# Hybrid block of SSD scan, stick-breaking attention and gated output projections

A Trainium2 kernel in Tile, and a series of changes to it. Each change is traced through the code, then its result is given.

The kernel splits projection operands into float32r high and low parts and forms each projection on TensorE from three products; `unit` computes two projections for two token blocks with seven block products that accumulate in PSUM. An SSD scan follows, then an attention loop over `steps`, in which `fill` draws matmuls from the generators `fill_y` and `fill_o` between attention work. Generators yield after each matmul, `tick` counts these yields, and `later` queues loads, splits and transposes for a given tick, so the ticks fix where such work stands in the traced code. `chain` keeps all TensorE work in traced order, `act` and `dve` do the same for some ScalarE and VectorE work inside `chain_pairs`, and Tile derives the waits from the traced reads and writes of each tile. SBUF operands share sixteen tags `h0` to `h15`, which later phases take over from earlier ones.

## The inputs

The reference program's inputs, by name, type and shape:

~~~text
x: float32 [1, 2048, 1024]
norm_pre: float32 [1, 1024]
w_in: float32 [1, 1024, 8720]
b_gate: float32 [1, 2048]
conv_w: float32 [1, 4, 1536]
conv_b: float32 [1, 1536]
dt_bias: float32 [1, 16]
a_log: float32 [1, 16]
d_skip: float32 [1, 16]
ssd_norm: float32 [1, 1024]
w_ssd_proj: float32 [1, 1024, 1024]
w_sb_proj: float32 [1, 1024, 1024]
w_out: float32 [1, 1024, 1024]
norm_post: float32 [1, 1024]
~~~

## The kernel

This version passes the check below. Parts that the changes do not touch are left out, as marked.

~~~python
import heapq
from contextlib import ExitStack
import concourse.bass as bass
import concourse.tile as tile
from concourse import mybir
from concourse._compat import with_exitstack
from concourse.masks import make_identity
F32 = mybir.dt.float32
F32R = mybir.dt.float32r
BF16 = mybir.dt.bfloat16
I32 = mybir.dt.int32
AF = mybir.ActivationFunctionType
ALU = mybir.AluOpType
PSUM = bass.MemoryType.PSUM
DRAM = bass.MemoryType.DRAM
P = 128
D = 1024
KT = D // P
TB = 512
HEADS = 16
HD = 64
EPS = 1e-6
WARM = 24
FW = (1.0, 1.0, 1.2, 1.2, 0.6)
COL_Z = 0
COL_X = 1024
COL_B = 2048
COL_C = 2304
COL_DT = 2560
COL_Q = 2576
COL_K = 3600
COL_V = 4624
COL_ZSB = 5648
COL_G = 6672
ROW_NP = 0
ROW_BG = 8
ROW_CW = 24
ROW_CB = 72
ROW_SN = 84
NROW = 92
@with_exitstack
def hybrid_kernel(ctx, tc, x, norm_pre, w_in, b_gate, conv_w, conv_b, dt_bias, a_log, d_skip,
                  ssd_norm, w_ssd_proj, w_sb_proj, w_out, norm_post, out, dbg=None):
    nc = tc.nc
    L = x.shape[1]
    NTB = L // TB
    NCH = L // P
    CPB = TB // P
# ... lines 49 to 51 left out
    def after(i, first):
        tc.add_manual_dep(
            i.ins, first.ins.name,
            mybir.DependencyInfo(mybir.DependencyClass.NoSync, mybir.DependencyReason.DATA),
            reason="order on one engine")
    def chain(i):
        if last_pe[0] is not None:
            after(i, last_pe[0])
        last_pe[0] = i
    def matmul(*a, **k):
        chain(nc.tensor.matmul(*a, **k))
    def transpose(*a):
        chain(nc.tensor.transpose(*a))
    def opened(*a, **k):
        cm = tc.tile_pool(*a, **k)
        return cm.__enter__(), lambda: cm.__exit__(None, None, None)
    cst = ctx.enter_context(tc.tile_pool(name="cst", bufs=1))
    drp = ctx.enter_context(tc.tile_pool(name="drp", bufs=1, space=DRAM))
    pp, close_pp = opened(name="pp", bufs=2, space=PSUM)
    ident = cst.tile([P, P], F32, name="ident")
    make_identity(nc, ident)
    tri = cst.tile([P, P], F32, name="tri")
# ... lines 74 to 76 left out
    ones = cst.tile([P, P], F32, name="ones")
    nc.vector.memset(ones, 1.0)
    pv = cst.tile([P, NROW], F32, name="pv")
    dsk = cst.tile([P, HEADS // 2], F32, name="dsk")
# ... lines 81 to 89 left out
    kst = [drp.tile([P, L], F32, name=f"kst{h}") for h in range(HEADS)]
    qst = [drp.tile([P, L], F32, name=f"qst{h}") for h in range(HEADS)]
    vst = [drp.tile([P, 4, NCH, HD], F32, name=f"vst{i}") for i in range(HEADS // 4)]
    csd = drp.tile([HEADS, L], F32, name="csd")
    hst = [drp.tile([P, KT, TB], F32, name=f"hst{t}") for t in range(NTB)]
    ytd = [drp.tile([D, TB], F32, name=f"ytd{t}") for t in range(NTB)]
    otd = [drp.tile([D, TB], F32, name=f"otd{t}") for t in range(NTB)]
    zsd = [drp.tile([D, TB], F32, name=f"zsd{t}") for t in range(NTB)]
    gtd = [drp.tile([2 * D, TB], F32, name=f"gtd{t}") for t in range(NTB)]
    prd = [drp.tile([D, TB], F32, name=f"prd{t}") for t in range(NTB)]
    KH = KT // 2
    hp, close_hp = opened(name="hp", bufs=1)
    def slot(i, dtype, name):
        return hp.tile([P, KH, TB], dtype, name=name, tag=f"h{i}", bufs=1)
    class Halves:
        def __init__(self, *parts):
            self.parts = parts
        def __getitem__(self, ix):
            p, k, c = ix
            return self.parts[k // KH][p, k % KH, c]
    hh, hl = {}, {}
    fixed = {"on": False}
    def act(i):
        if fixed["on"]:
            if "act" in fixed:
                after(i, fixed["act"])
            fixed["act"] = i
        return i
    def dve(i):
        if fixed["on"]:
            if "dve" in fixed:
                after(i, fixed["dve"])
            fixed["dve"] = i
        return i
    def free_order():
        fixed.clear()
        fixed["on"] = False
    def split(src, h, l, eng=None):
        act(nc.scalar.copy(h, src))
        i = (eng or nc.vector).tensor_tensor(l, src, h.bitcast(F32), op=ALU.subtract)
        if eng is None:
            dve(i)
    def product(ps, w, sh, sl):
        hi, lo = w
        for k in range(KT):
            wh, wl = hi[k // KH][:, k % KH, :], lo[k // KH][:, k % KH, :]
            matmul(ps, wh, sh[:, k, :], start=(k == 0), stop=False)
            yield
            matmul(ps, wh, sl[:, k, :], start=False, stop=False)
            yield
            matmul(ps, wl, sh[:, k, :], start=False, stop=(k == KT - 1))
            yield
    def proj(w, tb, done):
        ps = pp.tile([P, TB], F32, name="proj", tag="pp")
        yield from product(ps, w, hh[tb], hl[tb])
        done(ps)
    clock = [0, 0]
    events = []
    def later(delay, fn):
        clock[1] += 1
        heapq.heappush(events, (clock[0] + delay, clock[1], fn))
    def tick():
        clock[0] += 1
        while events and events[0][0] <= clock[0]:
            heapq.heappop(events)[2]()
    def run(gen):
        for _ in gen:
            tick()
    def flush():
        while events:
            heapq.heappop(events)[2]()
    def stage_qk(i, tb, hlt):
        c0 = COL_DT + i * P
        r = max(0, COL_Q - c0)
        while r < P:
            ch = c0 + r - COL_Q
            dst, ch = (qst, ch) if ch < D else (kst, ch - D)
            head, d0 = ch // HD, ch % HD
            n = min(HD - d0, P - r)
            dr = dst[head].rearrange("(s d) t -> d s t", s=2)
            nc.sync.dma_start(dr[d0:d0 + n, :, tb * TB:(tb + 1) * TB], hlt[r:r + n].bitcast(F32))
            r += n
    scn, close_scn = opened(name="sc", bufs=1)
    dtn = scn.tile([P, HEADS, NCH], F32, name="dtn")
    csn = scn.tile([P, HEADS, NCH], F32, name="csn")
    dec = scn.tile([P, HEADS, NCH], F32, name="dec")
    el = scn.tile([P, HEADS, NCH], F32, name="el")
# ... lines 177 to 179 left out
    WCOL = 272
    NRING = 8
    def ring_w(tag, bufs, dtype, cols):
        t = ws.tile([P, 2 * WCOL], dtype, name=tag, tag=tag, bufs=bufs)
        return t[:, :KH * P].rearrange("p (k c) -> p k c", c=P) if cols == P else \
            t[:, :2 * cols].rearrange("p (k c) -> p k c", c=cols)
    def load_w(half, col0):
        raw = ring_w("raw", 5, F32, P)
        nc.sync.dma_start(raw, w_in[half * KH * P:(half + 1) * KH * P, col0:col0 + P].rearrange("(k p) c -> p k c", p=P))
        return raw
    def split_w(raw, cols=P, eng=None):
        hi, lo = ring_w("whi", NRING, F32R, cols), ring_w("wlo", NRING, F32R, cols)
        split(raw, hi, lo, eng)
        return hi, lo
    def prep_n(col0, eng=None):
        pairs = [split_w(load_w(half, col0), eng=eng) for half in range(2)]
        return [p[0] for p in pairs], [p[1] for p in pairs]
    def piece2():
        return s1.tile([P, TB], F32, name="pc", tag="pc", bufs=8)
    def done_qk(i, tb):
        def done(ps):
            hlt = s1.tile([P, 2, TB], F32R, name="hlt", tag="hlt", bufs=3)
            act(nc.scalar.copy(hlt[:, 0, :], ps))
            dve(nc.vector.tensor_sub(hlt[:, 1, :], ps, hlt[:, 0, :].bitcast(F32)))
            stage_qk(i, tb, hlt)
        return done
    def done_z(j, tb, new=None):
        def done(ps):
            z = (new or piece2)()
            act(nc.scalar.activation(z, ps, AF.Sigmoid))
            dve(nc.vector.tensor_mul(z, z, ps))
            nc.sync.dma_start(zsd[tb][j * P:(j + 1) * P, :], z)
        return done
    def done_g(j, tb, new=None):
        def done(ps):
            z = (new or piece2)()
            act(nc.scalar.activation(z, ps, AF.Sigmoid, bias=pv[:, ROW_BG + j:ROW_BG + j + 1]))
            nc.sync.dma_start(gtd[tb][j * P:(j + 1) * P, :], z)
        return done
    TS = 8
    nat = {}
    def nat_slots(p):
        for t in range(2):
            tb = 2 * p + t
            his = [slot(4 * t + 2 * half, F32R, "nh") for half in range(2)]
            los = [slot(4 * t + 2 * half + 1, F32R, "nl") for half in range(2)]
            hh[tb], hl[tb] = Halves(*his), Halves(*los)
            for half in range(2):
                nat[half, t] = his[half], los[half]
    def load_x(p, t):
        ts = []
        for i in range(2):
            two = slot(TS + 2 * t + i, F32, "xs").rearrange("p k c -> p (k c)").rearrange("p (i d) -> p i d", d=D)
            for c in range(2):
                r0 = ((2 * p + t) * CPB + 2 * i + c) * P
                nc.sync.dma_start(two[:, c, :], x[r0:r0 + P, :])
                ts.append(two[:, c, :])
        return ts
    lead_in = []
    def normalize(xs, junk, first=False):
        for c0 in range(0, CPB, 2):
            ss, v, r, t = (s1.tile([P, 2], F32, name=n, tag=n, bufs=4) for n in ("ss", "v", "r", "t"))
# ... lines 242 to 253 left out
    def turn(tb, xs, k, direct):
        ps = sp1.tile([P, TB], F32, name="xtp", tag="x", bufs=2)
# ... lines 256 to 269 left out
    def sum_slots():
        for n in range(4):
            tops[n] = slot(TS + (2 * n + 4) % 8, F32R, "th"), slot(TS + (2 * n + 5) % 8, F32R, "tl")
    def sums(p, k):
        b11, b12, b21, b22 = (piece2() for _ in range(4))
        for b, t, half in ((b12, 1, 0), (b11, 0, 0), (b22, 1, 1), (b21, 0, 1)):
            nc.sync.dma_start(b, hst[2 * p + t][:, half * KH + k, :])
        nc.gpsimd.tensor_tensor(b11, b12, b11, op=ALU.subtract)
        nc.vector.tensor_tensor(b12, b22, b12, op=ALU.subtract)
        nc.gpsimd.tensor_tensor(b22, b22, b11, op=ALU.subtract)
        nc.gpsimd.tensor_tensor(b21, b21, b22, op=ALU.subtract)
        for n, b in enumerate((b11, b22, b12, b21)):
            split(b, tops[n][0][:, k, :], tops[n][1][:, k, :])
    def nat_load(p, t, half, k):
        b = piece2()
        nc.sync.dma_start(b, hst[2 * p + t][:, half * KH + k, :])
        split(b, nat[half, t][0][:, k, :], nat[half, t][1][:, k, :])
    ORDER = (1, 5, 6, 2, 7, 4, 3)
    MOVING = {1: lambda: nat[0, 0], 2: lambda: nat[1, 0], 3: lambda: nat[1, 1], 4: lambda: tops[3],
              5: lambda: tops[0], 6: lambda: tops[1], 7: lambda: tops[2]}
    class Weights:
        def __init__(self, c1, c2):
            self.cols, self.ops, self.src = (c1, c2), {}, None
        def load(self):
            c1, c2 = self.cols
            self.raw = [load_w(0, c1), load_w(0, c2), load_w(1, c2), load_w(1, c1)]
        def step(self, i):
            if i == 0:
                a11, a21, a22, a12 = self.raw
                s = [ring_w("sum", 4, F32, P) for _ in range(4)]
                nc.gpsimd.tensor_tensor(s[0], a21, a22, op=ALU.add)
                nc.gpsimd.tensor_tensor(s[1], s[0], a11, op=ALU.subtract)
                nc.gpsimd.tensor_tensor(s[2], a11, a21, op=ALU.subtract)
                nc.gpsimd.tensor_tensor(s[3], a12, s[1], op=ALU.subtract)
                self.src = {1: a11, 2: a12, 3: s[3], 4: a22, 5: s[0], 6: s[1], 7: s[2]}
            n = ORDER[i]
            self.ops[n] = split_w(self.src[n])
    def unit(w, dones, nxt, nxt2, first=False):
        a = sp1.tile([P, TB], F32, name="qa", tag="sa")
        c = sp1.tile([P, TB], F32, name="qc", tag="sc")
        d = sp1.tile([P, TB], F32, name="qd", tag="sd")
        def prod(n, bank, ks, start=False):
            whi, wlo = w.ops[n]
            bh, bl = MOVING[n]()
            for k in ks:
                for u, m in ((whi, bh), (whi, bl), (wlo, bh)):
                    matmul(bank, u[:, k, :], m[:, k, :], start=(start and k == ks[0] and m is bh and u is whi),
                           stop=(k == ks[-1] and u is wlo), skip_group_check=True)
                    yield
        def pre(i):
            if nxt is not None:
                nxt.step(i)
        al, lo2, hi2 = range(KH), range(0, KH // 2), range(KH // 2, KH)
        def copied():
            t = piece2()
            act(nc.scalar.copy(t, a))
            return t
        if first:
            yield from prod(5, c, al, True)
        yield from prod(1, a, al, True)
        p1 = copied()
        pre(0)
        if not first:
            yield from prod(5, c, al, True)
        yield from prod(6, a, al)
        u2 = copied()
        pre(1)
        yield from prod(2, d, lo2, True)
        yield from prod(7, a, al)
        u3 = copied()
        pre(2)
        yield from prod(2, d, hi2)
        dve(nc.vector.tensor_add(u3, u3, c))
        dve(nc.vector.tensor_add(p1, p1, d))
        dones[0, 0](p1)
        pre(3)
        yield from prod(4, a, al)
        dones[1, 0](a)
        pre(4)
        pre(5)
        dones[1, 1](u3)
        pre(6)
        yield from prod(3, c, al)
        if nxt2 is not None:
            nxt2.load()
        dve(nc.vector.tensor_add(u2, u2, c))
        dones[0, 1](u2)
    dps = sp1.tile([P, NCH, HEADS], F32, name="dps", tag="dps")
    def per_head(t):
        return t.unsqueeze(2).to_broadcast([P, HEADS, NCH])
    def done_dt(tb):
        stage = done_qk(0, tb)
        def done(ps):
            dtr = s1.tile([HEADS, TB], F32, name="dtr", tag="dtr", bufs=1)
            dve(nc.vector.tensor_copy(dtr, ps[:HEADS]))
            stage(ps)
            def tr():
                for c in range(CPB):
                    transpose(dps[:, tb * CPB + c, :], dtr[:, c * P:(c + 1) * P], ident[:HEADS, :HEADS])
            later(12, tr)
        return done
    def target(i, tb):
        kind, j = i
        return {"q": done_qk, "z": done_z, "g": done_g, "d": lambda j, tb: done_dt(tb)}[kind](j, tb)
    def col(i):
        kind, j = i
        return {"q": COL_DT, "d": COL_DT, "z": COL_ZSB, "g": COL_G}[kind] + j * P
    tiles = [("q", i) for i in range(2, 16)] + [("z", j) for j in range(1, 8)] + [("g", j) for j in range(1, 16)]
    pairs = [(tiles[i], tiles[i + 1]) for i in range(0, len(tiles), 2)]
    VW = 256
    vch = [(COL_V - 16, 16 + VW)] + [(COL_V + i * VW, VW) for i in range(1, 4)]
    kn = s1.tile([P, NCH, 16], F32, name="kn")
    def prep_v(i):
        c0, cw = vch[i]
        vh, vl = [], []
        for k in range(0, KT, 2):
            raw = ring_w("raw", 5, F32, cw)
            nc.sync.dma_start(raw, w_in[k * P:(k + 2) * P, c0:c0 + cw].rearrange("(k p) c -> p k c", p=P))
            h, l = split_w(raw, cw)
            vh += [h[:, 0, :], h[:, 1, :]]
            vl += [l[:, 0, :], l[:, 1, :]]
        return vh, vl
    def unit_v(i, c, wv):
        c0, cw = vch[i]
        vh, vl = wv
        off = cw - VW
        tb, o = c // CPB, (c % CPB) * P
        ps = sp1.tile([P, TB], F32, name="vps", tag=("sa", "sc", "sd")[c % 3])
        for k in range(KT):
            xh, xl = hh[tb][:, k, o:o + P], hl[tb][:, k, o:o + P]
            matmul(ps[:, :cw], xh, vh[k], start=(k == 0), stop=False)
            yield
            matmul(ps[:, :cw], xh, vl[k], start=False, stop=False)
            yield
            matmul(ps[:, :cw], xl, vh[k], start=False, stop=(k == KT - 1))
            yield
        if off:
            nc.vector.tensor_copy(kn[:, c, :], ps[:, :16])
        v = s1.tile([P, 4, HD], F32, name="vt", tag="vt", bufs=2)
        nc.scalar.copy(v, ps[:, off:cw].rearrange("p (h d) -> p h d", d=HD))
        nc.sync.dma_start(vst[i][:, :, c, :], v)
    def last_k():
        knf = kn.rearrange("p c d -> p (c d)")
        kd = kst[HEADS - 1].rearrange("(s d) t -> d s t", s=2)
        for r0 in range(0, NCH * 16, P):
            n = min(P, NCH * 16 - r0)
            tp = pp.tile([P, TB], F32, name="ktp", tag="pp")
            transpose(tp[:n, :P], knf[:, r0:r0 + n], ident)
            kt = s1.tile([P, 2, P], F32R, name="kt", tag="kt", bufs=1)
# ... lines 419 to 423 left out
    bias = scn.tile([P, HEADS], F32, name="bias")
    arow = scn.tile([P, HEADS], F32, name="arow")
# ... lines 426 to 444 left out
    HC = HEADS * NCH
    csf = csn.rearrange("p h c -> p (h c)")
    def cumulate(adt):
        adf = adt.rearrange("p h c -> p (h c)")
        csp = sp1.tile([P, TB], F32, name="csp", tag="x", bufs=2)
        matmul(csp[:, :HC], tri, adf, start=True, stop=True)
        ttp = sp1.tile([P, TB], F32, name="ttp", tag="x", bufs=2)
# ... lines 452 to 457 left out
    def cumulated():
        csv = csd.rearrange("h (c t) -> (h c) t", t=P)
        for r0 in range(0, HC, P):
            n = min(P, HC - r0)
            tp = sp1.tile([P, TB], F32, name="cstp", tag="x", bufs=2)
# ... lines 463 to 468 left out
    pvr = s1.tile([NROW, P], F32, name="pvr", bufs=1)
# ... lines 470 to 474 left out
    warm = sp1.tile([P, TB], F32, name="warm", tag="x", bufs=2)
# ... lines 476 to 481 left out
    pvp = pp.tile([P, TB], F32, name="pvp", tag="pp")
# ... lines 483 to 485 left out
    dsk_r = scn.tile([P, HEADS], F32, name="dsk_r")
# ... lines 487 to 509 left out
    later(4, sum_slots)
    for k in range(KH):
        later(5 + 40 * k, lambda k=k: sums(0, k))
    W = [Weights(col(p), col(q)) for p, q in pairs]
    later(96, W[0].load)
    for i in range(4):
        later(100 + 20 * i, lambda i=i: W[0].step(i))
    for c in range(2 * CPB):
        run(unit_v(0, c, wv))
    flush()
    for i in range(4, 7):
        W[0].step(i)
    def chain_pairs(p, work, first):
        work[1][1].load()
        fixed["on"] = True
        for i, ((m1, m2), w) in enumerate(work):
            dones = {(0, 0): target(m1, 2 * p), (0, 1): target(m1, 2 * p + 1),
                     (1, 0): target(m2, 2 * p), (1, 1): target(m2, 2 * p + 1)}
            run(unit(w, dones, *(work[i + n][1] if i + n < len(work) else None for n in (1, 2)), first and i == 0))
        free_order()
    chain_pairs(0, list(zip(pairs, W)), False)
    wv = prep_v(1)
    xs = [load_x(1, 0), load_x(1, 1)]
    junk = slot(TS + 7, F32, "junk").rearrange("p k c -> p (k c)")
    later(96, lambda: normalize(xs[0], junk))
    later(190, lambda: normalize(xs[1], junk))
    for k in range(KT):
        later(150 + 10 * k, lambda k=k: turn(2, xs[0], k, False))
        later(240 + 8 * k, lambda k=k: turn(3, xs[1], k, False))
    later(320, sum_slots)
    for k in range(KH):
        later(345 + 45 * k, lambda k=k: sums(1, k))
    PB = [(("d", 0), ("q", 1))] + pairs
    W = [Weights(col(p), col(q)) for p, q in PB]
    done_v = 0
    for i in range(1, 4):
        for c in range(2 * CPB):
            if c == 2 and i + 1 < 4:
                nxt = prep_v(i + 1)
            if i == 3 and c == 1:
                W[0].load()
                for j in range(4):
                    later(20 + 30 * j, lambda j=j: W[0].step(j))
            run(unit_v(i, c, wv))
        wv = nxt
    flush()
    for j in range(4, 7):
        W[0].step(j)
    nat_slots(1)
    for half, t, t0, gap in ((0, 0, 1, 3), (1, 0, 14, 4), (1, 1, 32, 6), (0, 1, 90, 20)):
        for k in range(KH):
            later(t0 + gap * k, lambda half=half, t=t, k=k: nat_load(1, t, half, k))
    chain_pairs(1, list(zip(PB, W)), True)
    wv = prep_v(0)
    bh = {}
    for t in range(2):
        bh[t] = [(slot(TS + 4 * t + 2 * half, F32R, "nh"), slot(TS + 4 * t + 2 * half + 1, F32R, "nl"))
                 for half in range(2) if (t, half) != (1, 1)]
    room = slot(TS + 7, F32, "room")
    def back(t, half, k):
        b = piece2()
        nc.sync.dma_start(b, hst[t][:, half * KH + k, :])
        split(b, bh[t][half][0][:, k, :], bh[t][half][1][:, k, :])
    box = {}
    later(4, lambda: box.update(adt=softplus(room)))
    later(150, lambda: cumulate(box["adt"]))
    later(200, cumulated)
    def last_back():
        bh[1].append((slot(TS + 6, F32R, "nh"), slot(TS + 7, F32R, "nl")))
# ... lines 579 to 599 left out
    WA = 4
    gz, close_gz = opened(name="gz", bufs=2)
    def prep_w(pool, bufs, src, col0, eng=None):
        hi, lo = [], []
        for half in range(2):
            raw = pool.tile([P, KH, P], F32, name="wraw", tag="wraw", bufs=2)
            nc.sync.dma_start(
                raw, src[half * KH * P:(half + 1) * KH * P, col0:col0 + P].rearrange("(k p) c -> p k c", p=P))
            h = pool.tile([P, KH, P], F32R, name="whi", tag="whi", bufs=bufs)
            nc.scalar.copy(h, raw)
            l = pool.tile([P, KH, P], F32R, name="wlo", tag="wlo", bufs=bufs)
            (eng or nc.vector).tensor_tensor(l, raw, h.bitcast(F32), op=ALU.subtract)
            hi.append(h)
            lo.append(l)
        return hi, lo
    def prep_a(col0, eng=None):
        return prep_w(wa, WA, w_in, col0, eng)
    def zb():
        return gz.tile([P, TB], F32, name="zb", tag="gz", bufs=2)
# ... lines 619 to 621 left out
    def chunked(t):
        return t.rearrange("p (c q) -> p c q", q=P)
    halo = {}
    def conv(ps, tb, ct, tag, bufs):
        xp = sa.tile([P, TB + 4], F32, name="xp", tag="xp", bufs=2)
# ... lines 627 to 632 left out
        acc = sa.tile([P, TB], F32, name="acc", tag="acc", bufs=1)
# ... lines 634 to 639 left out
        o = sa.tile([P, TB], F32, name=tag, tag=tag, bufs=bufs)
# ... lines 641 to 643 left out
    ZB = 3
    state = {}
    def tr4(dst, src):
        for c in range(CPB):
            transpose(dst[:, c * P:(c + 1) * P], src[:, c * P:(c + 1) * P], ident)
    def ssd(j, tb, xT, z, bn, sc, cT):
# ... lines 650 to 652 left out
        def tok(t):
            return t[:, hs, cs].rearrange("p h c -> p c h").unsqueeze(3).to_broadcast([P, CPB, 2, HD])
        def heads(t):
            return t.rearrange("p (c h d) -> p c h d", h=2, d=HD)
        def natural():
            ps = sp.tile([P, TB], F32, name="xnp", tag="tr", bufs=2)
            tr4(ps, xT)
            xd = box["xd"] = sa.tile([P, TB], F32, name="xd", tag="xd", bufs=2)
            nc.vector.tensor_tensor(heads(xd), heads(ps), tok(dtn), op=ALU.mult)
            xe = box["xe"] = sa.tile([P, TB], F32, name="xe", tag="xe", bufs=1)
            nc.gpsimd.tensor_tensor(heads(xe), heads(xd), tok(dec), op=ALU.mult)
        def decays():
            box["at"], box["ce"] = [], []
            for h in range(2):
                hd = 2 * j + h
                cb = sa.tile([P, TB], F32, name="csb", tag="csb", bufs=2)
                nc.sync.dma_start(cb, csd[hd:hd + 1, tb * TB:(tb + 1) * TB].to_broadcast([P, TB]))
                dl = sa.tile([P, TB], F32, name="dl", tag="dl", bufs=2)
# ... lines 671 to 680 left out
        def states():
            xe = box["xe"]
            stp = sp.tile([P, TB], F32, name="stp", tag="st", bufs=2)
# ... lines 684 to 686 left out
            S = box["S"] = sa.tile([P, CPB + 1, P], F32, name="S", tag="S", bufs=2)
# ... lines 688 to 698 left out
        def output(c0, c1):
            if c0 == 0:
                box["yp"] = sp.tile([P, TB], F32, name="yp", tag="y", bufs=2)
# ... lines 702 to 721 left out
    for g in range(2):
        bT, bn, sc, cT = [], [], [], []
        wc = prep_a(COL_C + g * P)
        def done_b(tb):
            def done(ps):
                b = conv(ps, tb, 8 + g, "bT", NTB)
                bT.append(b)
                def nat():
                    pt = sp.tile([P, TB], F32, name="bnp", tag="tr", bufs=2)
                    tr4(pt, b)
                    n = sa.tile([P, TB], F32, name="bn", tag="bn", bufs=NTB)
                    nc.scalar.copy(n, pt)
                    bn.append(n)
                later(40, nat)
            return done
        def done_c(tb):
            def done(ps):
                cc = conv(ps, tb, 10 + g, "cT", NTB)
                cT.append(cc)
                def scores():
                    pt = sp.tile([P, TB], F32, name="scp", tag="tr", bufs=2)
                    b = bT[tb]
                    for c in range(CPB):
                        cols = slice(c * P, (c + 1) * P)
                        matmul(pt[:, cols], b[:, cols], cc[:, cols], start=True, stop=True)
                    nc.vector.tensor_tensor(chunked(b), chunked(pt), tri.unsqueeze(1).to_broadcast([P, CPB, P]),
                                            op=ALU.mult)
                    sc.append(b)
                later(40, scores)
# ... lines 751 to 758 left out
        for j in range(4 * g, 4 * g + 4):
            for tb in range(NTB):
                zt = []
                def done_zs(ps):
                    z = sa.tile([P, TB], F32, name="zs", tag="zs", bufs=ZB)
                    nc.scalar.activation(z, ps, AF.Sigmoid)
                    nc.vector.tensor_mul(z, z, ps)
                    zt.append(z)
                def done_x(ps):
                    xT = conv(ps, tb, j, "xT", 3)
                    ssd(j, tb, xT, zt[0], bn, sc, cT)
                run(proj(wz, tb, done_zs))
                if tb == NTB - 1:
                    if j % 4 < 3:
                        wz = prep_a(COL_Z + (j + 1) * P)
                    elif g == 0:
                        wb = prep_a(COL_B + P)
                    else:
                        wz = prep_a(COL_ZSB)
                run(proj(wx, tb, done_x))
                if tb == NTB - 1 and j % 4 < 3:
                    wx = prep_a(COL_X + (j + 1) * P)
    wg = prep_a(COL_G)
    for tb in range(2):
        run(proj(wz, tb, done_z(0, tb, zb)))
        run(proj(wg, tb, done_g(0, tb, zb)))
    flush()
    close_sp()
    close_sa()
    ab, close_ab = opened(name="ab", bufs=1)
    ap, close_ap = opened(name="ap", bufs=1, space=PSUM)
    def pc():
        return ab.tile([P, TB], F32, name="pc", tag="pc", bufs=4)
    TBO = list(reversed(range(NTB)))
    Y0 = {0: 12, 1: 0}
    yops = {}
    box_y = {"n": 0}
    yparts = [None] * 4
    def ypart(n):
        i = n % 16
        if yparts[i // 4] is None:
            yparts[i // 4] = slot(8 + i // 4, F32, "yp")
        return yparts[i // 4][:, i % 4, :]
    def ypc():
        box_y["n"] += 1
        return ypart(box_y["n"] - 1)
    def y_prep(it, t0):
        tb = TBO[it]
        o = Y0[it % 2]
        box = {}
        raws = [[None] * 4, [None] * 4]
        def ops():
            box["h"] = Halves(slot(o, F32R, "yh"), slot(o + 1, F32R, "yh"))
            box["l"] = Halves(slot(o + 2, F32R, "yl"), slot(o + 3, F32R, "yl"))
            yops[tb] = box["h"], box["l"]
        def load(g):
            for k in range(4):
                raws[g][k] = ypc()
                nc.sync.dma_start(raws[g][k], ytd[tb][(4 * g + k) * P:(4 * g + k + 1) * P, :])
            box["s", g] = [ypc(), ypc()]
        def square(g, k):
            s0, s1 = box["s", g]
            nc.scalar.square(s0, raws[g][k])
            if k:
                nc.gpsimd.tensor_tensor(s0, s0, s1, op=ALU.add)
            box["s", g] = [s1, s0]
        def sums(g):
            acc = box["s", g][1]
            sps = pp.tile([P, TB], F32, name="sps", tag="pp")
            for c in range(CPB):
                matmul(sps[:, c:c + 1], acc[:, c * P:(c + 1) * P], ones[:, 0:1], start=True, stop=True)
            v, r, t = (ab.tile([P, CPB], F32, name=n, tag=n, bufs=1) for n in ("yv", "yr", "yt"))
            nc.vector.tensor_scalar(v, sps[:, :CPB], 1.0 / 512, EPS, op0=ALU.mult, op1=ALU.add)
            with tc.high_priority():
                newton_rsqrt(v, r, t)
            box["r", g] = r
        def spread(g):
            rb = pp.tile([P, TB], F32, name="rb", tag="pp")
            r = box["r", g]
            for c in range(CPB):
                matmul(rb[:, c * P:(c + 1) * P], r[:, c:c + 1].to_broadcast([P, P]), ident, start=True, stop=True)
            for k in range(4):
                kt = 4 * g + k
                nc.vector.scalar_tensor_tensor(raws[g][k], raws[g][k], pv[:, ROW_SN + kt:ROW_SN + kt + 1], rb,
                                               op0=ALU.mult, op1=ALU.mult)
        def put(g, k):
            split(raws[g][k], box["h"][:, 4 * g + k, :], box["l"][:, 4 * g + k, :])
        later(t0, ops)
        for g in range(2):
            later(t0 + 1 + g, lambda g=g: load(g))
            for k in range(4):
                later(t0 + 22 + 4 * (4 * g + k), lambda g=g, k=k: square(g, k))
                later(t0 + 104 + 4 * (4 * g + k), lambda g=g, k=k: put(g, k))
            later(t0 + 62 + 16 * g, lambda g=g: sums(g))
            later(t0 + 84 + 16 * g, lambda g=g: spread(g))
    def fill_y():
        units = [(tb, dt) for tb in TBO for dt in range(KT)]
        w = prep_w(wa, WA, w_ssd, 0)
        for n, (tb, dt) in enumerate(units):
            if dt == 0 and n // KT + 1 < NTB:
                y_prep(n // KT + 1, 12)
            nw = prep_w(wa, WA, w_ssd, units[n + 1][1] * P) if n + 1 < len(units) else None
            ps = pp.tile([P, TB], F32, name="proj", tag="pp")
            yield from product(ps, w, *yops[tb])
            w = nw
            gt = pc()
            nc.sync.dma_start(gt, gtd[tb][dt * P:(dt + 1) * P, :])
            nc.vector.tensor_mul(gt, gt, ps)
            nc.sync.dma_start(prd[tb][dt * P:(dt + 1) * P, :], gt)
# ... lines 868 to 871 left out
    def o_slots():
        oops["h"] = Halves(slot(4, F32R, "oh"), slot(5, F32R, "oh"))
        oops["l"] = Halves(slot(6, F32R, "ol"), slot(7, F32R, "ol"))
    def put_o(tb, k):
        o = pc()
        nc.sync.dma_start(o, otd[tb][k * P:(k + 1) * P, :])
        split(o, oops["h"][:, k, :], oops["l"][:, k, :])
    def head_done(h, qs):
        if h % 2 == 0:
            return
        if o_state["tb"] == qs:
            if h == 1:
                o_slots()
            later(8, lambda: put_o(qs, h // 2))
        else:
            done_heads.append((qs, h // 2))
# ... lines 888 to 897 left out
    def load_wo():
        s = [slot((12 + i) % 16, F32R, "wo").rearrange("p k c -> p (k c)").rearrange("p (i d) -> p i d", d=D)
             for i in range(8)]
        for k in range(KT):
            wo[k] = s[k // 2][:, k % 2, :], s[4 + k // 2][:, k % 2, :]
            def half(k, n):
                ns = slice(n * TB, (n + 1) * TB)
                raw = pc()
                nc.sync.dma_start(raw, w_o[k * P:(k + 1) * P, ns])
                split(raw, wo[k][0][:, ns], wo[k][1][:, ns])
            for n in range(2):
                later(4 + 10 * (2 * k + n), lambda k=k, n=n: half(k, n))
    npb = ab.tile([P, D], F32, name="npb")
    def fill_o(tb):
        if not wo:
            load_wo()
            nc.sync.dma_start(npb, norm_post.to_broadcast([P, D]))
        mh = Halves(slot(8, F32R, "mh"), slot(9, F32R, "mh"))
        ml = Halves(slot(10, F32R, "ml"), slot(11, F32R, "ml"))
        w = prep_w(wa, WA, w_sb, 0)
        for dt in range(KT):
            nw = prep_w(wa, WA, w_sb, (dt + 1) * P) if dt + 1 < KT else None
            ps = pp.tile([P, TB], F32, name="proj", tag="pp")
            gt, part = pc(), pc()
            nc.sync.dma_start(gt, gtd[tb][D + dt * P:D + (dt + 1) * P, :])
            nc.sync.dma_start(part, prd[tb][dt * P:(dt + 1) * P, :])
            yield from product(ps, w, oops["h"], oops["l"])
            w = nw
            nc.vector.tensor_mul(gt, gt, ps)
            nc.vector.tensor_add(gt, gt, part)
            split(gt, mh[:, dt, :], ml[:, dt, :])
        o_next(tb - 1)
        for c in range(CPB):
            cs = slice(c * P, (c + 1) * P)
            r0 = (tb * CPB + c) * P
            ss = ab.tile([P, 2], F32, name="ss", tag="ss", bufs=2)
            ots = []
            for n in range(2):
                ns = slice(n * TB, (n + 1) * TB)
                ps = pp.tile([P, TB], F32, name="outp", tag="pp")
                for k in range(KT):
                    woh, wol = wo[k]
                    matmul(ps, mh[:, k, cs], woh[:, ns], start=(k == 0), stop=False)
                    yield
                    matmul(ps, mh[:, k, cs], wol[:, ns], start=False, stop=False)
                    yield
                    matmul(ps, ml[:, k, cs], woh[:, ns], start=False, stop=(k == KT - 1))
                    yield
                ot = pc()
                nc.scalar.activation(ot, ps, AF.Square, accum_out=ss[:, n:n + 1])
                nc.vector.tensor_mul(ot, ps, npb[:, ns])
                ots.append(ot)
            v, r, t = (ab.tile([P, 1], F32, name=n, tag=n, bufs=2) for n in ("v1", "r1", "t1"))
            with tc.high_priority():
                nc.vector.tensor_add(v, ss[:, 0:1], ss[:, 1:2])
                nc.vector.tensor_scalar(v, v, 1.0 / D, EPS, op0=ALU.mult, op1=ALU.add)
                newton_rsqrt(v, r, t)
            for n in range(2):
                ns = slice(n * TB, (n + 1) * TB)
                xt = pc()
                nc.sync.dma_start(xt, x[r0:r0 + P, ns])
                nc.vector.scalar_tensor_tensor(xt, ots[n], r, xt, op0=ALU.mult, op1=ALU.add)
                nc.sync.dma_start(out[r0:r0 + P, ns], xt)
    steps = [(h, qs, kc) for qs in TBO for h in range(HEADS) for kc in reversed(range(qs + 1))]
    first_step = {qs: min(i for i, s in enumerate(steps) if s[1] == qs) for qs in TBO}
    LAG = 2
    KEEP = 96
    NF = len(FW)
    plan = []
    bounds = [1] + [first_step[qs] + LAG for qs in TBO[1:]] + [len(steps)]
    sizes = [NTB * KT * 24] + [2 * KT * 24] * (NTB - 1)
    gens = [fill_y()] + [fill_o(tb) for tb in TBO]
    for i in range(len(bounds) - 1):
        plan.append([bounds[i], bounds[i + 1], sizes[i] - (KEEP if i == len(bounds) - 2 else 0)])
    fills = {"i": 0, "left": plan[0][2], "pos": NF * (plan[0][1] - plan[0][0]), "acc": 0.0}
    def fill(s, i):
        f = fills
        if s < plan[0][0]:
            for _ in range(8):
                tick()
            return
        if f["i"] + 1 < len(plan) and s >= plan[f["i"] + 1][0]:
            for _ in gens[0]:
                tick()
            gens.pop(0)
            f["i"] += 1
            lo, hi, n = plan[f["i"]]
            f.update(left=n, pos=NF * (hi - lo), acc=0.0)
        if f["pos"] <= 0:
            return
        f["acc"] += f["left"] / f["pos"] * FW[i]
        f["pos"] -= 1
        while f["acc"] >= 1.0 and f["left"] > 0:
            f["acc"] -= 1.0
            f["left"] -= 1
            if next(gens[0], 0) == 0:
                f["left"] = 0
                break
            tick()
    kts, vts, qts, pos, carry, wts, tws = {}, {}, {}, {}, {}, {}, {}
    def attn_load(s):
        if s >= len(steps):
            return
        h, qs, kc = steps[s]
        if (h, qs) not in qts:
            qa = ab.tile([P, TB], F32R, name="qa", tag="qa", bufs=2)
            qb = ab.tile([P, TB], F32R, name="qb", tag="qb", bufs=2)
            cols = slice(qs * TB, (qs + 1) * TB)
            nc.sync.dma_start(qa.bitcast(F32), qst[h][:, cols])
            nc.sync.dma_start(qb[0:HD].bitcast(F32), qst[h][HD:P, cols])
            nc.sync.dma_start(qb[HD:P].bitcast(F32), qst[h][0:HD, cols])
            qts[h, qs] = qa, qb
        k = ab.tile([P, TB], F32R, name="kt", tag="kt", bufs=3)
        nc.sync.dma_start(k.bitcast(F32), kst[h][:, kc * TB:(kc + 1) * TB])
        v = ab.tile([P, CPB, HD], F32, name="vt", tag="vt", bufs=4)
        nc.sync.dma_start(v, vst[h // 4][:, h % 4, kc * CPB:(kc + 1) * CPB, :])
        kts[s], vts[s] = k, v
    def attn_qk(s, i):
        if s >= len(steps):
            return
        h, qs, kc = steps[s]
        diag = kc == qs
        W = (i + 1) * P if diag else TB
        qa, qb = qts[h, qs]
        k = kts[s]
        qc = slice(i * P, (i + 1) * P)
        lg = ap.tile([P, TB], F32, name="lg", tag="lg", bufs=2)
        matmul(lg[:, :W], qa[:, qc], k[:, :W], start=True, stop=False)
        matmul(lg[:, :W], qb[:, qc], k[:, :W], start=False, stop=True)
        t = ab.tile([P, TB + 1], F32, name="tc", tag="tc", bufs=4)
        nc.gpsimd.memset(t[:, W:W + 1], 1.0)
        nc.scalar.activation(t[:, :W], lg[:, :W], AF.Sigmoid, scale=-0.125)
        w = ab.tile([P, TB], F32, name="sw", tag="sw", bufs=5)
        nc.scalar.activation(w[:, :W], lg[:, :W], AF.Sigmoid, scale=0.125)
        if diag:
            nc.gpsimd.affine_select(out=t[:, W - P:W], in_=t[:, W - P:W], compare_op=ALU.is_gt, fill=1.0, base=0,
                                    pattern=[[-1, P]], channel_multiplier=1)
            nc.gpsimd.affine_select(out=w[:, W - P:W], in_=w[:, W - P:W], compare_op=ALU.is_gt, fill=0.0, base=0,
                                    pattern=[[-1, P]], channel_multiplier=1)
        tr = t[:, W::-1]
        nc.vector.tensor_tensor_scan(tr, tr, tr, 1.0 if diag else carry[h, qs, i], ALU.mult, ALU.min)
        (nc.gpsimd if i < 2 else nc.vector).tensor_tensor(w[:, :W], w[:, :W], t[:, 1:W + 1], op=ALU.mult)
        if kc > 0:
            c = ab.tile([P, 1], F32, name="cy", tag="cy", bufs=8)
            nc.gpsimd.tensor_copy(c, t[:, 0:1])
            carry[h, qs, i] = c
        tws[s, i] = w
    def attn_tr(s, i):
        h, qs, kc = steps[s]
        n = i + 1 if kc == qs else CPB
        tp = ap.tile([P, TB], F32, name="wtp", tag="wtp", bufs=2)
        sw = tws.pop((s, i))
        for kb in range(n):
            transpose(tp[:, kb * P:(kb + 1) * P], sw[:, kb * P:(kb + 1) * P], ident)
        if i == 0:
            wts[s] = ab.tile([P, CPB, TB], F32, name="wt", tag="wt", bufs=2)
            if kc == qs:
                nc.gpsimd.memset(wts[s][:, 1, 0:P], 0.0)
        src, dst = tp[:, 0:n * P].rearrange("p (k q) -> p k q", q=P), wts[s][:, 0:n, i * P:(i + 1) * P]
        if False:
            nc.vector.tensor_copy(dst, src)
        else:
            nc.scalar.copy(dst, src)
    def attn_av(s):
        h, qs, kc = steps[s]
        if (h, qs) not in pos:
            pos[h, qs] = ap.tile([P, TB], F32, name="po", tag="po", bufs=1)
        po, v = pos[h, qs], vts[s]
        wt = wts.pop(s)
        for kb in range(CPB):
            lo = kb * P if kc == qs and kb > 1 else 0
            e = (kb % 2) * HD
            matmul(po[e:e + HD, lo:], v[:, kb, :], wt[:, kb, lo:], start=(kc == qs and kb < 2),
                   stop=(kc == 0 and kb >= 2), skip_group_check=True)
        if kc == 0:
            e0 = (h % 2) * HD
            mine, other = slice(e0, e0 + HD), slice(HD - e0, P - e0)
            z = gz.tile([P, TB], F32, name="zl", tag="gz", bufs=2)
            nc.sync.dma_start(z[mine], zsd[qs][h * HD:(h + 1) * HD, :])
            o = gz.tile([P, TB], F32, name="o", tag="gz", bufs=2)
            nc.scalar.copy(o[mine], po[other])
            nc.vector.tensor_add(o[mine], o[mine], po[mine])
            nc.vector.tensor_mul(o[mine], o[mine], z[mine])
            nc.sync.dma_start(otd[qs][h * HD:(h + 1) * HD, :], o[mine])
            head_done(h, qs)
    attn_load(0)
    attn_load(1)
    y_prep(0, 1)
    for tb in range(2, NTB):
        run(proj(wz, tb, done_z(0, tb, zb)))
        if tb == NTB - 1:
            for i in range(CPB):
                later(1 + 6 * i, lambda i=i: attn_qk(0, i))
        run(proj(wg, tb, done_g(0, tb, zb)))
    for s in range(len(steps)):
        attn_load(s + 2)
        if s == 1:
            flush()
        for i in range(CPB):
            attn_tr(s, i)
            attn_qk(s + 1, i)
            fill(s, i)
            if i == 1 and s > 0:
                attn_av(s - 1)
                fill(s, CPB)
    attn_av(len(steps) - 1)
    for g in gens:
        run(g)
        flush()
    close_ap()
    close_ab()
# ... lines 1109 to 1115 left out
_INS = ["x", "norm_pre", "w_in", "b_gate", "conv_w", "conv_b", "dt_bias", "a_log", "d_skip",
        "ssd_norm", "w_ssd_proj", "w_sb_proj", "w_out", "norm_post"]
def kernel(**inputs):
# ... lines 1119 to 1123 left out
    for name in _INS:
        a = np.ascontiguousarray(inputs[name])
        arrays[f"in_{name}"] = a
        args.append(nc.dram_tensor(f"in_{name}", a.shape, mybir.dt.from_np(a.dtype), kind="ExternalInput").ap())
    shape = inputs["x"].shape
    args.append(nc.dram_tensor("out", shape, F32, kind="ExternalOutput").ap())
# ... lines 1130 to 1134 left out
~~~

## The check

Each version is built for the chip and then run in the instruction-level simulator with its race detector on. The run must end, and the outputs must be finite and agree with the reference within bounds. A version can fail by a data race (a PSUM bank conflict among them), a semaphore race, a deadlock, NaN or inf, wrong values, a read of memory that it has not written, or a refusal by the build. The simulator fills memory that was never written with NaN and refuses most reads of bytes that still belong to an earlier tile. Tile gives a tile its slot at its first write; tiles of one tag take their slots in the order in which the code first writes them, while other ready work may be reordered; a deadlock over slots is found when the kernel is built.

## Change 1, to the kernel above

~~~diff
--- before.py
+++ after.py
@@ -969,13 +969,9 @@
     gens = [fill_y()] + [fill_o(tb) for tb in TBO]
     for i in range(len(bounds) - 1):
         plan.append([bounds[i], bounds[i + 1], sizes[i] - (KEEP if i == len(bounds) - 2 else 0)])
-    fills = {"i": 0, "left": plan[0][2], "pos": NF * (plan[0][1] - plan[0][0]), "acc": 0.0}
+    fills = {"i": 0, "left": plan[0][2], "pos": NF * plan[0][1], "acc": 0.0}
     def fill(s, i):
         f = fills
-        if s < plan[0][0]:
-            for _ in range(8):
-                tick()
-            return
         if f["i"] + 1 < len(plan) and s >= plan[f["i"] + 1][0]:
             for _ in gens[0]:
                 tick()
@@ -1036,7 +1032,7 @@
                                     pattern=[[-1, P]], channel_multiplier=1)
         tr = t[:, W::-1]
         nc.vector.tensor_tensor_scan(tr, tr, tr, 1.0 if diag else carry[h, qs, i], ALU.mult, ALU.min)
-        (nc.gpsimd if i < 2 else nc.vector).tensor_tensor(w[:, :W], w[:, :W], t[:, 1:W + 1], op=ALU.mult)
+        (nc.gpsimd if i % 2 else nc.vector).tensor_tensor(w[:, :W], w[:, :W], t[:, 1:W + 1], op=ALU.mult)
         if kc > 0:
             c = ab.tile([P, 1], F32, name="cy", tag="cy", bufs=8)
             nc.gpsimd.tensor_copy(c, t[:, 0:1])
~~~

The change lets fill draw matmuls from fill_y from step 0 on, in place of eight bare ticks per call there, and alternates the attention weight multiply between GpSimd and VectorE by i. Two things are to be checked: whether every put into yops[TBO[0]] is traced before the fill_y matmul that reads it, and whether each multiply of w stays ordered after the scan of t on either engine.

`y_prep(0, 1)` queues `put(g, k)` at `t0 + 104 + 4 * (4 * g + k)`, which is ticks 105 to 133 after the call. Before the attention loop, `for tb in range(2, NTB):` runs four proj generators of 24 yields, 96 ticks with NTB = 4, and `flush()` waits for `s == 1`. `fill(0, 0)` now adds 768 / (5 * 66), about 2.33, to `acc` and draws two matmuls.

The first of them is `matmul(ps, wh, sh[:, k, :], start=(k == 0), stop=False)` with k = 0, traced at tick 96, nine ticks ahead of `put(0, 0)`. No traced instruction has written `box["h"]`, and a put traced later is ordered behind this read. Tag h12, which `yh` takes, still holds bytes of the `nh` tile in `bh[1]`. On a chip the product would use that old data too.

`tensor_tensor_scan` writes `tr`, a view of `t`, before the multiply reads `t[:, 1:W + 1]`. Both operands lie in SBUF, and Tile places the wait on either engine, so the second place holds. The first does not.

Verdict: it reads memory that it has not written, or goes out of bounds.

Result: the version read memory that it had not written, or went out of bounds.

~~~text
RuntimeError: Attempt to read data for sbuf tensor yh_14326 (id: 2007) accessed memory that's potentially conflicting with
  - nh_7960 (line 103, id: 1363)
~~~

## Change 2, to the kernel above

~~~diff
--- before.py
+++ after.py
@@ -327,20 +327,25 @@
         if first:
             yield from prod(5, c, al, True)
         yield from prod(1, a, al, True)
-        p1 = copied()
+        p1 = piece2()
+        nc.scalar.copy(p1, a)
         pre(0)
         if not first:
             yield from prod(5, c, al, True)
+        pre(1)
         yield from prod(6, a, al)
-        u2 = copied()
-        pre(1)
+        u2 = piece2()
+        with tc.high_priority():
+            nc.scalar.copy(u2, a)
         yield from prod(2, d, lo2, True)
         yield from prod(7, a, al)
-        u3 = copied()
+        u3 = piece2()
+        with tc.high_priority():
+            nc.scalar.copy(u3, a)
         pre(2)
         yield from prod(2, d, hi2)
-        dve(nc.vector.tensor_add(u3, u3, c))
-        dve(nc.vector.tensor_add(p1, p1, d))
+        nc.vector.tensor_add(u3, u3, c)
+        nc.vector.tensor_add(p1, p1, d)
         dones[0, 0](p1)
         pre(3)
         yield from prod(4, a, al)
~~~

The change takes unit's copies of a and two adds out of the fixed engine order, gives the u2 and u3 copies high priority, and calls pre(1) before prod(6). Two things are to be checked: whether each copy still reads a between the prods that surround it, and whether the whi and wlo slots that the earlier pre(1) needs have had all their reads issued.

`prod(1, a, al, True)` starts the sum in `a`; prod(6), prod(7) and prod(4) add to it without a start. `nc.scalar.copy(p1, a)` is traced after prod(1) and before prod(6), the `u2` copy between prod(6) and prod(7), the `u3` copy between prod(7) and prod(4). Tile makes each copy wait for the matmuls before it and makes the next prod into `a` wait for the copy; `tc.high_priority()` chooses only among ready work. The Trainium skill's PSUM page allows a synchronised read in the middle of an accumulation group and says that only TensorE changes the has_written bits, so the sum goes on intact. The two adds follow prod(5) and both halves of prod(2) through `c` and `d`.

`whi` and `wlo` have `NRING = 8` buffers, and each Weights makes seven tiles of each in ORDER. Eight tiles before that of `nxt.step(1)` stands `w.ops[1]`, last read by prod(1), whose twelve matmuls are traced before the moved `pre(1)`. Its source `s[0]` is written in `pre(0)`. Prod(6) reads `w.ops[6]`, a different tile, so every wait points back to traced work.

Verdict: it passes the check.

Result: the version passed the check.

## Change 3, on top of change 2

~~~diff
--- before.py
+++ after.py
@@ -108,27 +108,9 @@
             p, k, c = ix
             return self.parts[k // KH][p, k % KH, c]
     hh, hl = {}, {}
-    fixed = {"on": False}
-    def act(i):
-        if fixed["on"]:
-            if "act" in fixed:
-                after(i, fixed["act"])
-            fixed["act"] = i
-        return i
-    def dve(i):
-        if fixed["on"]:
-            if "dve" in fixed:
-                after(i, fixed["dve"])
-            fixed["dve"] = i
-        return i
-    def free_order():
-        fixed.clear()
-        fixed["on"] = False
     def split(src, h, l, eng=None):
-        act(nc.scalar.copy(h, src))
-        i = (eng or nc.vector).tensor_tensor(l, src, h.bitcast(F32), op=ALU.subtract)
-        if eng is None:
-            dve(i)
+        nc.scalar.copy(h, src)
+        (eng or nc.vector).tensor_tensor(l, src, h.bitcast(F32), op=ALU.subtract)
     def product(ps, w, sh, sl):
         hi, lo = w
         for k in range(KT):
@@ -199,21 +181,21 @@
     def done_qk(i, tb):
         def done(ps):
             hlt = s1.tile([P, 2, TB], F32R, name="hlt", tag="hlt", bufs=3)
-            act(nc.scalar.copy(hlt[:, 0, :], ps))
-            dve(nc.vector.tensor_sub(hlt[:, 1, :], ps, hlt[:, 0, :].bitcast(F32)))
+            nc.scalar.copy(hlt[:, 0, :], ps)
+            nc.vector.tensor_sub(hlt[:, 1, :], ps, hlt[:, 0, :].bitcast(F32))
             stage_qk(i, tb, hlt)
         return done
     def done_z(j, tb, new=None):
         def done(ps):
             z = (new or piece2)()
-            act(nc.scalar.activation(z, ps, AF.Sigmoid))
-            dve(nc.vector.tensor_mul(z, z, ps))
+            nc.scalar.activation(z, ps, AF.Sigmoid)
+            nc.vector.tensor_mul(z, z, ps)
             nc.sync.dma_start(zsd[tb][j * P:(j + 1) * P, :], z)
         return done
     def done_g(j, tb, new=None):
         def done(ps):
             z = (new or piece2)()
-            act(nc.scalar.activation(z, ps, AF.Sigmoid, bias=pv[:, ROW_BG + j:ROW_BG + j + 1]))
+            nc.scalar.activation(z, ps, AF.Sigmoid, bias=pv[:, ROW_BG + j:ROW_BG + j + 1])
             nc.sync.dma_start(gtd[tb][j * P:(j + 1) * P, :], z)
         return done
     TS = 8
@@ -304,7 +286,7 @@
                 self.src = {1: a11, 2: a12, 3: s[3], 4: a22, 5: s[0], 6: s[1], 7: s[2]}
             n = ORDER[i]
             self.ops[n] = split_w(self.src[n])
-    def unit(w, dones, nxt, nxt2, first=False):
+    def unit(w, dones, nxt, first=False):
         a = sp1.tile([P, TB], F32, name="qa", tag="sa")
         c = sp1.tile([P, TB], F32, name="qc", tag="sc")
         d = sp1.tile([P, TB], F32, name="qd", tag="sd")
@@ -320,10 +302,8 @@
             if nxt is not None:
                 nxt.step(i)
         al, lo2, hi2 = range(KH), range(0, KH // 2), range(KH // 2, KH)
-        def copied():
-            t = piece2()
-            act(nc.scalar.copy(t, a))
-            return t
+        if nxt is not None:
+            nxt.load()
         if first:
             yield from prod(5, c, al, True)
         yield from prod(1, a, al, True)
@@ -351,14 +331,12 @@
         yield from prod(4, a, al)
         dones[1, 0](a)
         pre(4)
+        dones[1, 1](u3)
+        yield from prod(3, c, al)
+        nc.vector.tensor_add(u2, u2, c)
         pre(5)
-        dones[1, 1](u3)
+        dones[0, 1](u2)
         pre(6)
-        yield from prod(3, c, al)
-        if nxt2 is not None:
-            nxt2.load()
-        dve(nc.vector.tensor_add(u2, u2, c))
-        dones[0, 1](u2)
     dps = sp1.tile([P, NCH, HEADS], F32, name="dps", tag="dps")
     def per_head(t):
         return t.unsqueeze(2).to_broadcast([P, HEADS, NCH])
@@ -366,7 +344,7 @@
         stage = done_qk(0, tb)
         def done(ps):
             dtr = s1.tile([HEADS, TB], F32, name="dtr", tag="dtr", bufs=1)
-            dve(nc.vector.tensor_copy(dtr, ps[:HEADS]))
+            nc.vector.tensor_copy(dtr, ps[:HEADS])
             stage(ps)
             def tr():
                 for c in range(CPB):
@@ -525,13 +503,10 @@
     for i in range(4, 7):
         W[0].step(i)
     def chain_pairs(p, work, first):
-        work[1][1].load()
-        fixed["on"] = True
         for i, ((m1, m2), w) in enumerate(work):
             dones = {(0, 0): target(m1, 2 * p), (0, 1): target(m1, 2 * p + 1),
                      (1, 0): target(m2, 2 * p), (1, 1): target(m2, 2 * p + 1)}
-            run(unit(w, dones, *(work[i + n][1] if i + n < len(work) else None for n in (1, 2)), first and i == 0))
-        free_order()
+            run(unit(w, dones, work[i + 1][1] if i + 1 < len(work) else None, first and i == 0))
     chain_pairs(0, list(zip(pairs, W)), False)
     wv = prep_v(1)
     xs = [load_x(1, 0), load_x(1, 1)]
@@ -1041,7 +1016,7 @@
                                     pattern=[[-1, P]], channel_multiplier=1)
         tr = t[:, W::-1]
         nc.vector.tensor_tensor_scan(tr, tr, tr, 1.0 if diag else carry[h, qs, i], ALU.mult, ALU.min)
-        (nc.gpsimd if i < 2 else nc.vector).tensor_tensor(w[:, :W], w[:, :W], t[:, 1:W + 1], op=ALU.mult)
+        (nc.gpsimd if i % 2 else nc.vector).tensor_tensor(w[:, :W], w[:, :W], t[:, 1:W + 1], op=ALU.mult)
         if kc > 0:
             c = ab.tile([P, 1], F32, name="cy", tag="cy", bufs=8)
             nc.gpsimd.tensor_copy(c, t[:, 0:1])
@@ -1059,7 +1034,7 @@
             if kc == qs:
                 nc.gpsimd.memset(wts[s][:, 1, 0:P], 0.0)
         src, dst = tp[:, 0:n * P].rearrange("p (k q) -> p k q", q=P), wts[s][:, 0:n, i * P:(i + 1) * P]
-        if False:
+        if i == 3:
             nc.vector.tensor_copy(dst, src)
         else:
             nc.scalar.copy(dst, src)
~~~

The change drops the fixed ScalarE and VectorE order, loads weights one unit ahead, moves pre(5) and pre(6) behind prod(3), and redistributes some attention work over engines. Two things are to be checked: whether the pc, hlt, whi and wlo slots can be granted without a cyclic wait, and whether each Weights.load precedes its step(0) and finds raw slots whose readers are already traced.

Each unit that has a `nxt` makes seven `whi` and seven `wlo` tiles from rings of eight, so `nxt.step(i)` has a buffer once `w.ops[ORDER[i - 1]]` and the tiles before it have had their last reads. For `pre(1)` to `pre(6)` these are ops 1, 5, 6, 2, 7 and 4, and each one's prod is traced earlier; `pre(0)` reuses a tile last read before this unit. A unit makes at most seven `pc` tiles of its own against eight buffers. In the first unit of `chain_pairs(1, ...)`, `p1` is followed by five nat_load pieces, `u2` and `u3` before `dones[0, 0](p1)`, eight tiles in all. Each `hlt` has its copy, subtraction and stores traced inside one `done`. Every slot wait therefore points backward in the trace, as `chain` does, and no circle closes without the fixed order.

`nxt.load()` stands at the top of `unit`, and `pre(0)`, which is `nxt.step(0)`, follows prod(1). A load takes four of five `raw` buffers. Their earlier readers are `w`'s steps and, for the first of the four, work traced before `w` was loaded; all seven steps of `w` end with the preceding unit's `pre(6)`, or before chain_pairs for `W[0]`.

Verdict: it passes the check.

Result: the version passed the check.

## Change 4, on top of change 3

~~~diff
--- before.py
+++ after.py
@@ -180,7 +180,7 @@
         return s1.tile([P, TB], F32, name="pc", tag="pc", bufs=8)
     def done_qk(i, tb):
         def done(ps):
-            hlt = s1.tile([P, 2, TB], F32R, name="hlt", tag="hlt", bufs=3)
+            hlt = s1.tile([P, 2, TB], F32R, name="hlt", tag="hlt", bufs=2)
             nc.scalar.copy(hlt[:, 0, :], ps)
             nc.vector.tensor_sub(hlt[:, 1, :], ps, hlt[:, 0, :].bitcast(F32))
             stage_qk(i, tb, hlt)
@@ -329,9 +329,9 @@
         dones[0, 0](p1)
         pre(3)
         yield from prod(4, a, al)
+        dones[1, 1](u3)
+        pre(4)
         dones[1, 0](a)
-        pre(4)
-        dones[1, 1](u3)
         yield from prod(3, c, al)
         nc.vector.tensor_add(u2, u2, c)
         pre(5)
@@ -377,7 +377,7 @@
         vh, vl = wv
         off = cw - VW
         tb, o = c // CPB, (c % CPB) * P
-        ps = sp1.tile([P, TB], F32, name="vps", tag=("sa", "sc", "sd")[c % 3])
+        ps = pp.tile([P, TB], F32, name="vps", tag="pp")
         for k in range(KT):
             xh, xl = hh[tb][:, k, o:o + P], hl[tb][:, k, o:o + P]
             matmul(ps[:, :cw], xh, vh[k], start=(k == 0), stop=False)
@@ -536,9 +536,9 @@
     for j in range(4, 7):
         W[0].step(j)
     nat_slots(1)
-    for half, t, t0, gap in ((0, 0, 1, 3), (1, 0, 14, 4), (1, 1, 32, 6), (0, 1, 90, 20)):
+    for half, t in ((0, 0), (1, 0), (1, 1), (0, 1)):
         for k in range(KH):
-            later(t0 + gap * k, lambda half=half, t=t, k=k: nat_load(1, t, half, k))
+            later(1 + (6 if t == 0 else 14) * (k + KH * half), lambda half=half, t=t, k=k: nat_load(1, t, half, k))
     chain_pairs(1, list(zip(PB, W)), True)
     wv = prep_v(0)
     bh = {}
@@ -758,10 +758,10 @@
                 run(proj(wx, tb, done_x))
                 if tb == NTB - 1 and j % 4 < 3:
                     wx = prep_a(COL_X + (j + 1) * P)
-    wg = prep_a(COL_G)
-    for tb in range(2):
+    for tb in range(NTB):
         run(proj(wz, tb, done_z(0, tb, zb)))
-        run(proj(wg, tb, done_g(0, tb, zb)))
+        if tb == 0:
+            wg = prep_a(COL_G)
     flush()
     close_sp()
     close_sa()
@@ -828,9 +828,9 @@
             later(t0 + 1 + g, lambda g=g: load(g))
             for k in range(4):
                 later(t0 + 22 + 4 * (4 * g + k), lambda g=g, k=k: square(g, k))
-                later(t0 + 104 + 4 * (4 * g + k), lambda g=g, k=k: put(g, k))
-            later(t0 + 62 + 16 * g, lambda g=g: sums(g))
-            later(t0 + 84 + 16 * g, lambda g=g: spread(g))
+                later(t0 + 74 + 4 * (4 * g + k), lambda g=g, k=k: put(g, k))
+            later(t0 + 42 + 16 * g, lambda g=g: sums(g))
+            later(t0 + 56 + 16 * g, lambda g=g: spread(g))
     def fill_y():
         units = [(tb, dt) for tb in TBO for dt in range(KT)]
         w = prep_w(wa, WA, w_ssd, 0)
@@ -944,18 +944,14 @@
     KEEP = 96
     NF = len(FW)
     plan = []
-    bounds = [1] + [first_step[qs] + LAG for qs in TBO[1:]] + [len(steps)]
+    bounds = [0] + [first_step[qs] + LAG for qs in TBO[1:]] + [len(steps)]
     sizes = [NTB * KT * 24] + [2 * KT * 24] * (NTB - 1)
     gens = [fill_y()] + [fill_o(tb) for tb in TBO]
     for i in range(len(bounds) - 1):
         plan.append([bounds[i], bounds[i + 1], sizes[i] - (KEEP if i == len(bounds) - 2 else 0)])
-    fills = {"i": 0, "left": plan[0][2], "pos": NF * (plan[0][1] - plan[0][0]), "acc": 0.0}
+    fills = {"i": 0, "left": plan[0][2], "pos": NF * plan[0][1], "acc": 0.0}
     def fill(s, i):
         f = fills
-        if s < plan[0][0]:
-            for _ in range(8):
-                tick()
-            return
         if f["i"] + 1 < len(plan) and s >= plan[f["i"] + 1][0]:
             for _ in gens[0]:
                 tick()
@@ -1062,17 +1058,15 @@
             head_done(h, qs)
     attn_load(0)
     attn_load(1)
-    y_prep(0, 1)
-    for tb in range(2, NTB):
-        run(proj(wz, tb, done_z(0, tb, zb)))
+    y_prep(0, 26)
+    for tb in range(NTB):
         if tb == NTB - 1:
             for i in range(CPB):
                 later(1 + 6 * i, lambda i=i: attn_qk(0, i))
         run(proj(wg, tb, done_g(0, tb, zb)))
+    flush()
     for s in range(len(steps)):
         attn_load(s + 2)
-        if s == 1:
-            flush()
         for i in range(CPB):
             attn_tr(s, i)
             attn_qk(s + 1, i)
~~~

The change retimes nat_load and y_prep, moves unit_v to pp, cuts hlt to two buffers, swaps two dones, regroups the gate projections and starts fills at step 0. Two things are to be checked: whether all proj reads of hh[0] and hh[1] are traced before y_prep(0, 26) overwrites their slots, and whether nat_load fills each piece of nat[1, 1] before the first unit's prod(3) reads it.

The `bh` tiles take h8 to h11 for block 0 and h12 to h15 for block 1. All z projections are now traced before `attn_load(0)`. After `y_prep(0, 26)`, the wg projections read block 0 in matmuls 0 to 23 and block 1 in 24 to 47. Its first load, into h8, falls on tick 27, and its puts into h12 to h15 start at tick 100, so this place holds.

`chain_pairs(1, list(zip(PB, W)), True)` makes its first unit trace prod(5), prod(1), prod(6), half of prod(2), prod(7), the other half and prod(4): 12 + 12 + 12 + 6 + 12 + 6 + 12 = 72 matmuls, one tick each. Prod(3) then takes matmuls 72 to 83, three per k, and `MOVING[3]` is `nat[1, 1]`.

Its loads fall due at 1 + 14 * (k + 4), ticks 57, 71, 85 and 99. Pieces 0 and 1 precede matmuls 72 and 75. Matmul 78 reads piece 2 of the `nh` tile seven ticks before its load is traced. Those bytes of tag h6 still belong to the earlier `nh`, and a chip would multiply that stale data too.

Verdict: it reads memory that it has not written, or goes out of bounds.

Result: the version read memory that it had not written, or went out of bounds.

~~~text
RuntimeError: Attempt to read data for sbuf tensor nh_4901 (id: 797) accessed memory that's potentially conflicting with
  - nh_202 (line 103, id: 26)
~~~

## Change 5, on top of change 3

~~~diff
--- before.py
+++ after.py
@@ -180,7 +180,7 @@
         return s1.tile([P, TB], F32, name="pc", tag="pc", bufs=8)
     def done_qk(i, tb):
         def done(ps):
-            hlt = s1.tile([P, 2, TB], F32R, name="hlt", tag="hlt", bufs=3)
+            hlt = s1.tile([P, 2, TB], F32R, name="hlt", tag="hlt", bufs=2)
             nc.scalar.copy(hlt[:, 0, :], ps)
             nc.vector.tensor_sub(hlt[:, 1, :], ps, hlt[:, 0, :].bitcast(F32))
             stage_qk(i, tb, hlt)
@@ -758,10 +758,10 @@
                 run(proj(wx, tb, done_x))
                 if tb == NTB - 1 and j % 4 < 3:
                     wx = prep_a(COL_X + (j + 1) * P)
-    wg = prep_a(COL_G)
-    for tb in range(2):
+    for tb in range(NTB):
         run(proj(wz, tb, done_z(0, tb, zb)))
-        run(proj(wg, tb, done_g(0, tb, zb)))
+        if tb == 0:
+            wg = prep_a(COL_G)
     flush()
     close_sp()
     close_sa()
@@ -828,9 +828,9 @@
             later(t0 + 1 + g, lambda g=g: load(g))
             for k in range(4):
                 later(t0 + 22 + 4 * (4 * g + k), lambda g=g, k=k: square(g, k))
-                later(t0 + 104 + 4 * (4 * g + k), lambda g=g, k=k: put(g, k))
-            later(t0 + 62 + 16 * g, lambda g=g: sums(g))
-            later(t0 + 84 + 16 * g, lambda g=g: spread(g))
+                later(t0 + 74 + 4 * (4 * g + k), lambda g=g, k=k: put(g, k))
+            later(t0 + 42 + 16 * g, lambda g=g: sums(g))
+            later(t0 + 56 + 16 * g, lambda g=g: spread(g))
     def fill_y():
         units = [(tb, dt) for tb in TBO for dt in range(KT)]
         w = prep_w(wa, WA, w_ssd, 0)
@@ -944,18 +944,14 @@
     KEEP = 96
     NF = len(FW)
     plan = []
-    bounds = [1] + [first_step[qs] + LAG for qs in TBO[1:]] + [len(steps)]
+    bounds = [0] + [first_step[qs] + LAG for qs in TBO[1:]] + [len(steps)]
     sizes = [NTB * KT * 24] + [2 * KT * 24] * (NTB - 1)
     gens = [fill_y()] + [fill_o(tb) for tb in TBO]
     for i in range(len(bounds) - 1):
         plan.append([bounds[i], bounds[i + 1], sizes[i] - (KEEP if i == len(bounds) - 2 else 0)])
-    fills = {"i": 0, "left": plan[0][2], "pos": NF * (plan[0][1] - plan[0][0]), "acc": 0.0}
+    fills = {"i": 0, "left": plan[0][2], "pos": NF * plan[0][1], "acc": 0.0}
     def fill(s, i):
         f = fills
-        if s < plan[0][0]:
-            for _ in range(8):
-                tick()
-            return
         if f["i"] + 1 < len(plan) and s >= plan[f["i"] + 1][0]:
             for _ in gens[0]:
                 tick()
@@ -1034,7 +1030,7 @@
             if kc == qs:
                 nc.gpsimd.memset(wts[s][:, 1, 0:P], 0.0)
         src, dst = tp[:, 0:n * P].rearrange("p (k q) -> p k q", q=P), wts[s][:, 0:n, i * P:(i + 1) * P]
-        if i == 3:
+        if False:
             nc.vector.tensor_copy(dst, src)
         else:
             nc.scalar.copy(dst, src)
~~~

The change cuts hlt to two buffers, regroups the z and gate projections, shortens y_prep's delays, starts fills at step 0 and evacuates all of wtp on ScalarE. Two things are to be checked: whether all proj reads of hh[0] and hh[1] are traced before y_prep(0, 1) overwrites their slots, and whether square, sums, spread and put keep their order within each group.

The diff leaves `y_prep(0, 1)` and `for tb in range(2, NTB):` in place. Blocks 0 and 1 are last projected in the z loop, traced wholly before that call, so nothing reads them after their slots are taken over.

Within y_prep, group 0 has squares at ticks 23 to 35, sums at 43, spread at 57 and puts at 75 to 87; group 1 has 39 to 51, 59, 73 and 91 to 103. Four projections advance 96 ticks, so fill_y reads k = 6 and 7 from ticks 114 and 117, behind their puts. That order holds.

The gates decide. The old loop ran `run(proj(wg, tb, done_g(0, tb, zb)))` for tb 0 and 1; the new one runs only wz, and the remaining wg loop covers tb 2 and 3. `tiles` lists gates from j = 1. Rows 0 to 127 of `gtd[0]` and `gtd[1]` therefore have no writer. fill_y walks TBO as 3, 2, 1, 0 and meets `gtd[1]` first, at dt = 0: `nc.sync.dma_start(gt, gtd[tb][dt * P:(dt + 1) * P, :])` loads rows that were never written, which the simulator holds as NaN.

Verdict: it produces NaN or inf.

Result: the version produced NaN or inf.

~~~text
NonfiniteError: gtd1_129 has 65536 nan elements, 100%
~~~
